# A change to a kernel

A Trainium2 kernel in raw Bass. Each change is traced through the code before it is run; then its result is given, and at the end why.

## The inputs

From the reference program:

~~~python
D_MODEL = 1024
BATCH = 1
SEQ = 1024
DEPTH = 1
MIX_WIDTH = D_MODEL
ATT_WIDTH = MIX_WIDTH // 2
SGU_WIDTH = MIX_WIDTH - ATT_WIDTH
DIFF_HEADS = 4
DIFF_HEAD_DIM = ATT_WIDTH // DIFF_HEADS // 2
DIFF_VALUE_DIM = 2 * DIFF_HEAD_DIM
ROPE_DIM = DIFF_HEAD_DIM // 4
ROPE_THETA = 500000.0
QBLOCK = 128
SGU_GROUPS = 4
SGU_GROUP_WIDTH = SGU_WIDTH // SGU_GROUPS
CHUNK = 128
Q_COLS = DIFF_HEADS * 2 * DIFF_HEAD_DIM
K_COLS = DIFF_HEADS * 2 * DIFF_HEAD_DIM
V_COLS = DIFF_HEADS * DIFF_VALUE_DIM
IN_COLS = Q_COLS + K_COLS + V_COLS + 2 * SGU_WIDTH
N_GROUPS = 4
EXPERTS_PER_GROUP = 8
N_EXPERTS = N_GROUPS * EXPERTS_PER_GROUP
TOP_K_IN_GROUP = 2
D_FF_EXPERT = D_MODEL // 2
RMS_EPS = 1e-6
NEG_INF = -1e30
kernel_name = "hymba_diffattn_sgu_hmoe_layer"
~~~

The reference program's inputs, by name, type and shape:

~~~text
x: float32 [1, 1024, 1024]
positions: int32 [1, 1024]
norm_mix_g: float32 [1, 1024]
w_in: float32 [1, 1024, 2560]
q_norm_g: float32 [1, 64]
k_norm_g: float32 [1, 64]
lambda_q1: float32 [1, 64]
lambda_k1: float32 [1, 64]
lambda_q2: float32 [1, 64]
lambda_k2: float32 [1, 64]
diff_out_norm_g: float32 [1, 128]
sgu_ln_g: float32 [1, 512]
sgu_ln_b: float32 [1, 512]
sgu_w: float32 [1, 4, 128, 128]
sgu_b: float32 [1, 4, 128]
sgu_out_norm_g: float32 [1, 4, 128]
w_out: float32 [1, 1024, 1024]
norm_ffn_g: float32 [1, 1024]
router_group_w: float32 [1, 1024, 4]
router_group_b: float32 [1, 4]
router_expert_w: float32 [1, 1024, 32]
router_expert_b: float32 [1, 32]
expert_w_gate: float32 [1, 32, 1024, 512]
expert_w_up: float32 [1, 32, 1024, 512]
expert_w_down: float32 [1, 32, 512, 1024]
~~~

## The kernel

This version passes the check below. Parts that the changes do not touch are left out, as marked.

~~~python
from contextlib import ExitStack
import numpy as np
import concourse.bass as bass
from concourse import mybir
ALU = mybir.AluOpType
ACT = mybir.ActivationFunctionType
AX = mybir.AxisListType
F32 = mybir.dt.float32
F32R = mybir.dt.float32r
BF16 = mybir.dt.bfloat16
I32 = mybir.dt.int32
P = 128
BANK = 512
KB = 1024
D = 1024
SEQ = 1024
T = SEQ // P
KD = D // P
H = 4
DH = 64
QK = 2 * H
ROPE = DH // 4
HALF = ROPE // 2
THETA = 500000.0
G = 4
WB = 512
NB_IN = 5
EPS = 1e-6
LAMBDA_INIT = 0.2
NEG = -1e30
NG, EG = 4, 8
NE = NG * EG
F = 512
OVER = 2 * SEQ // P - 1
NT = NE + OVER + 2
NTHR = SEQ // P - 1
ROUNDS = ((0, 2), (2, 6), (6, OVER))
EMPTY = 1 << 20
SV, SU, Q, K, V = range(5)
COLUMN = {Q: 0, K: 1, V: 2, SU: 3, SV: 4}
STEPS = NB_IN * KD
CHUNKS = 6
AHEAD = 5
CHUNK = 3 * D * F // CHUNKS // P
PROBS = 3
RAW, RING = 8, 4
def build(nc, x, positions, norm_mix_g, w_in, q_norm_g, k_norm_g, lambda_q1, lambda_k1, lambda_q2,
# ... lines 48 to 51 left out
    with ctx:
        hn2_dram = nc.dram_tensor("hn2_rows", [SEQ, D], F32).ap()
        y_dram = nc.dram_tensor("expert_rows", [2 * SEQ, D], F32).ap()
        base = -(-nc.sbuf_base // 64) * 64
        A = base + 31 * KB
        B = A + 64 * KB
        C = B + 80 * KB
        at_const = [base]
        def place(name, shape, dt, offset):
            return nc.alloc_sbuf_tensor_at(name, shape, dt, offset=offset)
        def const(name, shape, dt):
            size = int(np.prod(shape[1:])) * (2 if dt == BF16 else 4)
            t = place(name, shape, dt, at_const[0])
            at_const[0] += -(-size // 32) * 32
            assert at_const[0] <= A, name
            return t
# ... lines 68 to 104 left out
        sq = const("sq", [P, 2, WB], F32)
        rp = const("rp", [P, 4, QK, HALF], F32)
        nmax = const("nmax", [P, 2 * H * T], F32)
        lsum = const("lsum", [P, H * T, 2], F32)
        linv = const("linv", [P, H * T, 2], F32)
        mixc = const("mixc", [P, H * T], F32)
        hn_hi = place("hn_hi", [P, KD, SEQ], F32R, A)
        hn_lo = place("hn_lo", [P, KD, SEQ], F32R, A + 32 * KB)
        qT = place("qT", [P, H, SEQ], F32, A)
        kT = place("kT", [P, H, SEQ], F32, A + 16 * KB)
        att = place("att", [P, T, WB], F32, A + 32 * KB)
        h = place("h", [P, T, D], F32, A)
        hn2 = place("hn2", [P, 2, D], F32, B + 40 * KB)
        sq2 = place("sq2", [P, D], F32, at_gmix)
        hnT2 = place("hnT2", [P, KD, P], F32, at_ln)
        lg = place("lg", [P, T, NG + NE], F32, at_sq)
        actT_hi = place("actT_hi", [P, F // P, P], F32R, A + 36 * KB)
        actT_lo = place("actT_lo", [P, F // P, P], F32R, A + 52 * KB)
        q = place("q", [P, T, WB], F32, B)
        k = place("k", [P, T, WB], F32, B + 16 * KB)
        v = place("v", [P, T, WB], F32, B + 32 * KB)
        sv = place("sv", [P, T, WB], F32, B + 48 * KB)
        su = place("su", [P, T, WB], F32, B + 64 * KB)
        xin = place("xin", [P, T, D], F32, B + 40 * KB)
        xs = place("xs", [P, 2, D], F32, B + 16 * KB)
        sq1 = place("sq1", [P, D], F32, B + 24 * KB)
        wsm = place("wsm", [P, G, P], F32, B + 32 * KB)
        prob = place("prob", [P, PROBS, 2, SEQ], F32, B)
        probT = place("probT", [P, 2, T, P], F32, B + 48 * KB)
        mix_hi = place("mix_hi", [P, 2, KD, P], F32R, B)
        mix_lo = place("mix_lo", [P, 2, KD, P], F32R, B + 8 * KB)
        w_raw = place("w_raw", [P, RAW, WB], F32, C)
        w_hi = place("w_hi", [P, RING, WB], F32R, C + 16 * KB)
        w_lo = place("w_lo", [P, RING, WB], F32R, C + 24 * KB)
        wo_raw = place("wo_raw", [P, KD, D], F32, C)
        wo_lo = place("wo_lo", [P, KD, D], F32R, C)
        wo_hi = [place(f"wo_hi{kk}", [P, D], F32R, at + 4 * KB * (kk % n)) for kk, (at, n) in
                 enumerate(4 * [(A + 48 * KB, 4)] + 2 * [(B + 24 * KB, 2)] + 2 * [(B + 56 * KB, 2)])]
        ew_raw = place("ew_raw", [P, CHUNKS, CHUNK], F32, B)
        ew_lo = place("ew_lo", [P, CHUNKS, CHUNK], F32R, B)
        ew_hi = place("ew_hi", [P, CHUNKS, CHUNK], F32R, B + CHUNKS * CHUNK * 4)
        xg = place("xg", [P, D], F32, C + 16 * KB)
        xT_hi = place("xT_hi", [P, KD, P], F32R, C + 20 * KB)
        xT_lo = place("xT_lo", [P, KD, P], F32R, A + 48 * KB)
        y = place("y", [P, D], F32, C + 24 * KB)
        gact = place("gact", [P, F], F32, C + 28 * KB)
        hid = place("hid", [P, F], F32, C + 30 * KB)
        yin = place("yin", [P, T, 2, D], F32, B)
        R = A + 38 * KB
        at_r = [R]
        def scratch(name, shape, dt=F32):
            size = int(np.prod(shape[1:])) * (2 if dt == BF16 else 4)
            t = place(name, shape, dt, at_r[0])
            at_r[0] += -(-size // 32) * 32
            assert at_r[0] <= A + 48 * KB, name
            return t
        r8 = {n: scratch(n, [P, T]) for n in ("gmax", "gsum", "pgrp", "grank", "m1", "r1", "m2", "r2", "dm", "e2",
                                                "den", "gate1", "gate2")}
        gd = scratch("gd", [P, T, NG])
        grk = scratch("grk", [P, T, NG])
# ... lines 165 to 198 left out
        PS = [ctx.enter_context(nc.psum_tensor(f"ps{i}", [P, 2 * BANK], F32)) for i in range(4)]
        def bank(i):
            return PS[i // 2][:, BANK * (i % 2):BANK * (i % 2) + BANK]
        def q_bank(t):
            return bank(6 - 2 * (t % 2))
        def k_bank(t):
            return bank(7 - 2 * (t % 2))
        def sem(name):
            return ctx.enter_context(nc.semaphore(name))
# ... lines 208 to 222 left out
        qk_turned, qT_done, kT_done, sg_ready, sg_gated, sg_done = (
            sem(n) for n in ("qk_turned", "qT_done", "kT_done", "sg_ready", "sg_gated", "sg_done"))
        s_ready, max_done, exp_done, a_ready, a_turned, aT_done, o_ready, o_done = (
            sem(n) for n in ("s_ready", "max_done", "exp_done", "a_ready", "a_turned", "aT_done", "o_ready", "o_done"))
        att_done = sem("att_done")
        mix_turned, mix_hi_done, mix_lo_done = sem("mix_turned"), sem("mix_hi_done"), sem("mix_lo_done")
        wo_hi_done, wo_lo_done, mixed = sem("wo_hi_done"), sem("wo_lo_done"), sem("mixed")
        h_ready, ss2_ready, hn2_ready = sem("h_ready"), sem("ss2_ready"), sem("hn2_ready")
        hn2_out = [sem("hn2_out0"), sem("hn2_out1")]
# ... lines 232 to 249 left out
        def w_slice(s):
            c = w_cols[s // KD]
            return w_in[0, (s % KD) * P:(s % KD + 1) * P, c * WB:(c + 1) * WB]
        def expert_chunk(e, c):
            w = (expert_w_gate, expert_w_up, expert_w_down)[c // 2]
            rows = w.shape[2] // 2
            return w[0, bass.ds(e, 1), (c % 2) * rows:(c % 2 + 1) * rows, :].rearrange("o (k p) n -> p (o k) n", p=P)
        def by_row(ew, c):
            return ew[:, c, :].rearrange("p (k n) -> p k n", n=F if c < 4 else D)
        SMALL = [(lng[:, :], sgu_ln_g.broadcast_to([P, WB])), (lnb[:, :], sgu_ln_b.broadcast_to([P, WB])),
                 (gsgu[:, :], sgu_out_norm_g.rearrange("l g d -> l (g d)").broadcast_to([P, WB])),
# ... lines 261 to 272 left out
        def done_groups(u):
            return sum(-(-(w // H + 1) // 4) for w in range(u + 1))
        def more_tiles(engine, tile, first=0):
            for start, end in ROUNDS:
                e = engine.value_load(eidi[0:1, 0, start:start + 1], min_val=0, max_val=NE)
                with engine.If(e < NE):
                    with engine.Fori(first + start, first + end) as o:
                        e = engine.value_load(eidi[0:1, 0, bass.ds(o - first if first else o, 1)], min_val=0,
                                              max_val=NE)
                        with engine.If(e < NE):
                            tile(o)
        norm_at = {12: (su, 0), 13: (att, 0), 14: (su, 1), 16: (att, 1), 17: (su, 2), 18: (att, 2), 19: (su, 3),
                   20: (su, 4), 21: (att, 3), 22: (su, 5), 23: (su, 6), 24: (su, 7), 25: (att, 4), 27: (att, 5),
                   31: (att, 6), 32: (att, 7)}
        normed = list(norm_at.values())
        block = ctx.enter_context(nc.Block())
        @block.sync
# ... lines 290 to 317 left out
            def load_more(o):
                weights = sp.value_load(eidi[0:1, 1, bass.ds(o, 1)], min_val=0, max_val=NE - 1)
                for c in range(CHUNKS):
                    sp.wait_ge(chunk_used, CHUNKS * (NE - 1) + CHUNKS * o + c + 1)
                    sp.dma_start(by_row(ew_raw, c), expert_chunk(weights, c)).then_inc(ew_in[c], 16)
# ... lines 323 to 331 left out
        def _(pool):
            steps = [0]
            def link(ins):
                steps[0] += 1
                ins.then_inc(pool_step, 1)
                pool.wait_ge(pool_step, steps[0])
            pool.memset(onesb[:, :], 1.0).then_inc(made, 1)
# ... lines 339 to 351 left out
            def rstd(dst, src, n):
                link(pool.tensor_scalar(dst, src, 1.0 / n, EPS, ALU.mult, ALU.add))
                return pool.tensor_tensor(dst, dst, half[:, 0:dst.shape[1]], ALU.pow)
# ... lines 355 to 372 left out
            def rotate(n):
# ... lines 374 to 384 left out
                pool.wait_ge(pool_step, steps[0])
                pool.tensor_tensor(x1, rp[:, 0], rp[:, 1], ALU.subtract).then_inc(qk_done, 1)
                pool.tensor_tensor(x2, rp[:, 2], rp[:, 3], ALU.add).then_inc(qk_done, 1)
            pool.wait_ge(sin_done, 2)
# ... lines 389 to 395 left out
            rotate(2 * T - 1)
            for kk in range(KD):
                pool.wait_ge(wo_hi_done, kk + 1)
                pool.tensor_tensor(wo_lo[:, kk, :], wo_raw[:, kk, :], wo_hi[kk][:, :].bitcast(F32), ALU.subtract)\
                    .then_inc(wo_lo_done, 1)
            for i, (m, t) in enumerate(normed):
                mt = m[:, t, :].rearrange("p (g d) -> p g d", d=P)
# ... lines 403 to 407 left out
                if m is su:
                    pool.tensor_tensor(su[:, t, :], su[:, t, :], gsgu[:, :], ALU.mult).then_inc(sg_done, 1)
                else:
                    pool.tensor_tensor(mt, mt, gatt[:, :].unsqueeze(1).broadcast_to([P, H, P]), ALU.mult)\
                        .then_inc(att_done, 1)
# ... lines 413 to 428 left out
            for c in range(AHEAD):
                pool.wait_ge(ew_hi_done, c + 1)
                pool.tensor_tensor(ew_lo[:, c, :], ew_raw[:, c, :], ew_hi[:, c, :].bitcast(F32), ALU.subtract)\
                    .then_inc(ew_lo_done, 1)
            pool.wait_ge(slots_ready, 1)
            last_token, last_row = pool.to_reg(SEQ - 1), pool.to_reg(2 * SEQ - 1)
            def fetch_rows(i, is_set, times):
                pool.tensor_copy(idx1[:, :], slots[:, bass.ds(i, 1), 0]).then_inc(is_set, 1)
                for b in range(2):
                    pool.wait_ge(hn2_out[b], 16 * T // 2)
                pool.wait_ge(is_set, times)
                pool.indirect_dma_start(
                    out=xg[:, :], out_offset=None, in_=hn2_dram,
                    in_offset=bass.IndirectOffsetOnAxis(ap=idx1[:, 0:1], axis=0),
                    bounds_check=last_token, oob_is_err=False).then_inc(rows_in, 16)
# ... lines 444 to 468 left out
        def _(act):
            def copy(dst, src):
                return nc.scalar.activation(dst, src, ACT.Copy)
            def square_x(t):
                act.wait_ge(x_in[t], 16)
                if t:
                    act.wait_ge(ss_ready, t)
                nc.scalar.activation(sq1[:, :], xin[:, t, :], ACT.Square,
                                     accum_out=ss[:, t:t + 1]).then_inc(ss_ready, 1)
            def split_w(s):
                act.wait_ge(w_in_sem[s % RAW], 16 * (s // RAW + 1))
                if s >= RING:
                    act.wait_ge(w_used, s - RING + 1)
                copy(w_hi[:, s % RING, :], w_raw[:, s % RAW, :]).then_inc(w_hi_done, 1)
            for t in range(3):
                square_x(t)
            for t in range(T):
                if t + 3 < T:
                    square_x(t + 3)
                act.wait_ge(x_turned, t + 1)
                copy(hn_hi[:, :, P * t:P * t + P], PS[t % 2][:, :].rearrange("p (k n) -> p k n", n=P))\
                    .then_inc(hn_hi_done, 1)
            for s in range(RING):
# ... lines 492 to 497 left out
            def evacuate(j):
                for t in range(T):
                    if t < T - 1:
                        act.wait_ge(acc_ready, (T - 1) * j + t + 1)
                    else:
                        act.wait_ge(w_used, KD * (j + 1))
                    dst = {SV: sv, SU: su, Q: q, K: k, V: v}[j]
                    nc.scalar.activation(dst[:, t, :], bank(t), ACT.Gelu if j in (SV, SU) else ACT.Copy)\
                        .then_inc(acc_out, 1)
            for s in range(STEPS):
# ... lines 508 to 510 left out
                    split_w(s + RING)
            for t in range(T):
                act.wait_ge(qk_turned, 2 * t + 1)
                copy(qT[:, :, P * t:P * t + P], q_bank(t).rearrange("p (h n) -> p h n", n=P)).then_inc(qT_done, 1)
            def exponentials(u, m):
                n = u // H + 1
                act.wait_ge(max_done, 2 * u + m + 1)
                if u >= PROBS:
                    act.wait_ge(a_turned, done_groups(u - PROBS))
                nc.scalar.activation(prob[:, u % PROBS, m, 0:P * n], PS[(2 * u + m) % 3][:, 0:P * n], ACT.Exp,
                                     bias=nmax[:, 2 * u + m:2 * u + m + 1],
                                     accum_out=lsum[:, u, m:m + 1]).then_inc(exp_done, 1)
            def turned_out(u, group):
                w = min(4, u // H + 1 - 4 * group)
                act.wait_ge(a_turned, done_groups(u - 1) + group + 1)
                if u >= 2:
                    act.wait_ge(o_ready, u - 1)
                copy(probT[:, u % 2, 4 * group:4 * group + w, :],
                     bank(6)[:, 0:P * w].rearrange("p (k n) -> p k n", n=P)).then_inc(aT_done, 1)
            def sum_squares(i):
                m, t = normed[i]
                if m is su:
                    act.wait_ge(sg_gated, 2 * G if t >= T // 2 else G)
                else:
                    act.wait_ge(o_done, H * (t + 1))
                act.wait_ge(inv_done, max(2 * T, 2 * T + i - 1))
                for g in range(H):
                    nc.scalar.activation(sq[:, i % 2, P * g:P * g + P], m[:, t, P * g:P * g + P], ACT.Square,
                                         accum_out=sums[:, i % 2, g:g + 1]).then_inc(sums_done, 1)
            act.wait_ge(wo_in, 16)
            exponentials(0, 0)
            exponentials(0, 1)
            for u in range(H * T):
                if u + 1 < H * T:
                    exponentials(u + 1, 0)
                turned_out(u, 0)
                if u + 1 < H * T:
                    exponentials(u + 1, 1)
                if u >= H * T // 2:
                    turned_out(u, 1)
                if u < KD:
                    copy(wo_hi[u][:, :], wo_raw[:, u, :]).then_inc(wo_hi_done, 1)
                if u in norm_at:
                    sum_squares(list(norm_at).index(u))
            sum_squares(2 * T - 1)
            def upper_mixed(t):
                act.wait_ge(mix_turned, t + 1)
                copy(mix_hi[:, t % 2, :, :], PS[0][:, :].rearrange("p (k n) -> p k n", n=P))\
                    .then_inc(mix_hi_done, 1)
            def second_norm(t):
                act.wait_ge(h_ready, 2 * t + 2)
                if t:
                    act.wait_ge(ss2_ready, t)
                nc.scalar.activation(sq2[:, :], h[:, t, :], ACT.Square,
                                     accum_out=ss2[:, t:t + 1]).then_inc(ss2_ready, 1)
            def norm_out(t):
                act.wait_ge(hn2_ready, t + 1)
                act.dma_start(hn2_dram[P * t:P * t + P, :], hn2[:, t % 2, :]).then_inc(hn2_out[t % 2], 16)
                act.wait_ge(h_turned, t + 1)
                if t:
                    act.wait_ge(logits, t)
                copy(hnT2[:, :, :], PS[1][:, :].rearrange("p (k n) -> p k n", n=P)).then_inc(hT_done, 1)
            upper_mixed(0)
            for t in range(T + 1):
                if t:
                    second_norm(t - 1)
                if t + 1 < T:
                    upper_mixed(t + 1)
                if t:
                    norm_out(t - 1)
            def split_chunks(i, chunks):
                for c in chunks:
                    act.wait_ge(ew_in[c], 16 * i + 16)
                    copy(ew_hi[:, c, :], ew_raw[:, c, :]).then_inc(ew_hi_done, 1)
            def turn_rows(i):
                act.wait_ge(rows_turned, i + 1)
                copy(xT_hi[:, :, :], PS[1][:, :].rearrange("p (k n) -> p k n", n=P)).then_inc(xT_hi_done, 1)
            def tile(i, ahead):
                act.wait_ge(chunk_used, CHUNKS * i + 2)
                nc.scalar.activation(gact[:, :], bank(0), ACT.Silu).then_inc(silu_done, 1)
                split_chunks(i, range(AHEAD, CHUNKS))
                act.wait_ge(hid_turned, i + 1)
                copy(actT_hi[:, :, :], bank(4).rearrange("p (k n) -> p k n", n=P)).then_inc(actT_hi_done, 1)
                turn_rows(i + 1)
                if ahead:
                    split_chunks(i + 1, range(AHEAD - 1))
                act.wait_ge(chunk_used, CHUNKS * i + CHUNKS)
                act.wait_ge(idx2_set, i + 1)
                copy(y[:, 0:BANK], bank(6)).then_inc(ya_done, 1)
                if ahead:
                    split_chunks(i + 1, range(AHEAD - 1, AHEAD))
            act.wait_ge(mixed, 2 * T)
# ... lines 603 to 612 left out
            def one_more(o):
                split_chunks(o + NE, range(AHEAD))
                tile(o + NE, False)
            more_tiles(act, one_more)
        @block.vector
        def _(dve):
            steps = [0]
            def link(ins):
                steps[0] += 1
                ins.then_inc(dve_step, 1)
                dve.wait_ge(dve_step, steps[0])
            def residual(t, b):
                if b == 0:
                    dve.wait_ge(hx_in[t], 16)
                dve.wait_ge(mixed, 2 * t + b + 1)
                dst = h[:, t, BANK * b:BANK * b + BANK]
                dve.tensor_tensor(dst, bank(4 + b), dst, ALU.add).then_inc(h_ready, 1)
            def take_logits(t):
                dve.wait_ge(logits, t + 1)
                dve.tensor_tensor(lg[:, t, :], bank(6 + t % 2)[:, 0:NG + NE], rbias[:, :], ALU.add).then_inc(lg_done, 1)
            dve.wait_ge(gmix_in, 16)
            def scale_x(t):
                dve.wait_ge(rs_ready, t + 1)
                if t >= 2:
                    dve.wait_ge(x_turned, t - 1)
                dve.scalar_tensor_tensor(out=xs[:, t % 2, :], in0=xin[:, t, :], scalar=rs[:, t:t + 1],
                                         in1=gmix[:, :], op0=ALU.mult, op1=ALU.mult).then_inc(xs_ready, 1)
            def lower(dst, turned, hi, t):
                return dve.tensor_tensor(dst[:, :, P * t:P * t + P],
                                         turned.rearrange("p (k n) -> p k n", n=P),
                                         hi[:, :, P * t:P * t + P].bitcast(F32), ALU.subtract)
            scale_x(0)
            for t in range(T):
                if t + 1 < T:
                    scale_x(t + 1)
                dve.wait_ge(hn_hi_done, t + 1)
                lower(hn_lo, PS[t % 2][:, :], hn_hi, t).then_inc(hn_lo_done, 1)
            def split_w(s):
                dve.wait_ge(w_hi_done, s + 1)
                dve.tensor_tensor(w_lo[:, s % RING, :], w_raw[:, s % RAW, :], w_hi[:, s % RING, :].bitcast(F32),
                                  ALU.subtract).then_inc(w_lo_done, 1)
            for s in range(RING):
                split_w(s)
# ... lines 656 to 661 left out
            ROUND = 1.5 * 2.0 ** 23
# ... lines 663 to 665 left out
            link(dve.tensor_scalar(turns, turns, ROUND, None, ALU.add))
            link(dve.tensor_scalar(turns, turns, ROUND, None, ALU.subtract))
            for c in (T1, T2, float(np.float32(T3))):
                link(dve.scalar_tensor_tensor(out=a0, in0=turns, scalar=-c, in1=a0, op0=ALU.mult, op1=ALU.add))
            LIM = 3.1415925
# ... lines 671 to 677 left out
            dve.wait_ge(lam_exp, 1)
            link(dve.tensor_tensor(lam[:, 4:5], lam[:, 3:4], lam[:, 2:3], ALU.subtract))
            link(dve.tensor_scalar(lam[:, 5:6], lam[:, 4:5], -LAMBDA_INIT, None, ALU.add))
            dve.wait_ge(ws_turned, 1)
            dve.tensor_copy(wsT[:, :, :], bank(7).rearrange("p (g n) -> p g n", n=P)).then_inc(ws_out, 1)
            def layer_norm(t):
                dve.wait_ge(acc_out, T * SV + t + 1)
                if t:
                    dve.wait_ge(mv_ready, t)
                link(dve.bn_stats(stat[:, :], sv[:, t, :]))
                dve.bn_aggr(mv[:, t, :], stat[:, :]).then_inc(mv_ready, 1)
            def item(n):
                return (q, k)[n // T][:, n % T, :].rearrange("p (g d) -> p g d", d=DH)
            def norm_sums(n):
                dve.wait_ge(acc_out, T * Q + n + 1)
                if n >= 2:
                    dve.wait_ge(inv_done, n - 1)
                if n:
                    dve.wait_ge(sums_done, n)
                link(dve.tensor_tensor(sq[:, 0, :], item(n), item(n), ALU.mult))
                dve.reduce_sum(sums[:, n % 2, :], sq[:, 0, :].rearrange("p (g d) -> p g d", d=DH), AX.X)\
                    .then_inc(sums_done, 1)
            def scale(n):
                dve.wait_ge(inv_done, n + 1)
                link(dve.tensor_tensor(item(n), item(n), inv[:, n % 2, :].unsqueeze(2).broadcast_to([P, QK, DH]),
                                       ALU.mult))
                dve.tensor_tensor(item(n), item(n), (gq, gk)[n // T][:, :].unsqueeze(1).broadcast_to([P, QK, DH]),
                                  ALU.mult).then_inc(scaled, 1)
# ... lines 706 to 719 left out
                c0, g = T // 2 * (i // G), i % G
                dve.wait_ge(sg_ready, i + 1)
                dst = su[:, c0:c0 + T // 2, P * g:P * g + P]
                dve.scalar_tensor_tensor(out=dst, in0=bank(i % 6).rearrange("p (c d) -> p c d", d=P),
                                         scalar=bs[:, g:g + 1], in1=dst, op0=ALU.add, op1=ALU.mult)\
                    .then_inc(sg_gated, 1)
            for t in range(T):
                dve.wait_ge(qk_turned, 2 * t + 2)
                dve.tensor_copy(kT[:, :, P * t:P * t + P], k_bank(t).rearrange("p (h n) -> p h n", n=P))\
                    .then_inc(kT_done, 1)
            def maximum(u, m):
                n = u // H + 1
                dve.wait_ge(s_ready, 2 * u + m + 1)
                dve.tensor_reduce(nmax[:, 2 * u + m:2 * u + m + 1], PS[(2 * u + m) % 3][:, 0:P * n], AX.X, ALU.max,
                                  negate=True).then_inc(max_done, 1)
            def combine(u):
                n = u // H + 1
                dve.wait_ge(exp_done, 2 * u + 2)
                link(dve.reciprocal(linv[:, u, :], lsum[:, u, :]))
                link(dve.scalar_tensor_tensor(out=mixc[:, u:u + 1], in0=lsum[:, u, 0:1], scalar=lam[:, 5:6],
                                              in1=linv[:, u, 1:2], op0=ALU.mult, op1=ALU.mult))
                dve.scalar_tensor_tensor(out=prob[:, u % PROBS, 0, 0:P * n], in0=prob[:, u % PROBS, 1, 0:P * n],
                                         scalar=mixc[:, u:u + 1], in1=prob[:, u % PROBS, 0, 0:P * n],
                                         op0=ALU.mult, op1=ALU.add).then_inc(a_ready, 1)
            def head_out(u):
                t, hd = u // H, u % H
                dve.wait_ge(o_ready, u + 1)
                dve.tensor_scalar(att[:, t, P * hd:P * hd + P], bank(7)[:, 0:P], linv[:, u, 0:1], None, ALU.mult)\
                    .then_inc(o_done, 1)
            maximum(0, 0)
            maximum(0, 1)
            maximum(1, 0)
            for u in range(H * T):
                if u + 1 < H * T:
                    maximum(u + 1, 1)
                combine(u)
                if u + 2 < H * T:
                    maximum(u + 2, 0)
                if u >= 2:
                    head_out(u - 2)
            head_out(H * T - 2)
            head_out(H * T - 1)
            def lower_mixed(t):
                dve.wait_ge(mix_hi_done, t + 1)
                dve.tensor_tensor(mix_lo[:, t % 2, :, :], PS[0][:, :].rearrange("p (k n) -> p k n", n=P),
                                  mix_hi[:, t % 2, :, :].bitcast(F32), ALU.subtract).then_inc(mix_lo_done, 1)
            def second_norm(t):
                dve.wait_ge(rs2_ready, t + 1)
                if t >= 2:
                    dve.wait_ge(hn2_out[t % 2], 16 * (t // 2))
                    dve.wait_ge(h_turned, t - 1)
                dve.scalar_tensor_tensor(out=hn2[:, t % 2, :], in0=h[:, t, :], scalar=rs2[:, t:t + 1],
                                         in1=gffn[:, :], op0=ALU.mult, op1=ALU.mult).then_inc(hn2_ready, 1)
            lower_mixed(0)
            for t in range(T + 1):
                if t:
                    residual(t - 1, 1)
                if t + 1 < T:
                    lower_mixed(t + 1)
                if t:
                    second_norm(t - 1)
                if t < T:
                    residual(t, 0)
                if t >= 2:
                    take_logits(t - 2)
            take_logits(T - 1)
            dve.wait_ge(lg_done, T)
            dve.wait_ge(rtab, 5)
            R8 = {n: m[:, :] for n, m in r8.items()}
            def over(m, shape):
                return m.unsqueeze(2).broadcast_to(shape)
            gs, es = [P, T, NG], [P, T, NE]
            link(dve.tensor_reduce(R8["gmax"], lg[:, :, 0:NG], AX.X, ALU.max))
            dve.tensor_tensor(gd[:, :, :], lg[:, :, 0:NG], over(R8["gmax"], gs), ALU.subtract).then_inc(gd_ready, 1)
            dve.wait_ge(gd_ready, 1)
            link(dve.scalar_tensor_tensor(out=grk[:, :, :], in0=gd[:, :, :], scalar=0.0,
                                          in1=revg[:, :].unsqueeze(1).broadcast_to(gs),
                                          op0=ALU.is_equal, op1=ALU.mult))
            link(dve.tensor_reduce(R8["grank"], grk[:, :, :], AX.X, ALU.max))
            link(dve.tensor_tensor(pen[:, :, :], grk[:, :, :], over(R8["grank"], gs), ALU.is_equal))
            link(dve.tensor_scalar(pen[:, :, :], pen[:, :, :], -1.0, -NEG, ALU.add, ALU.mult))
            link(dve.tensor_tensor(ev[:, :, :].rearrange("p t (g e) -> p t g e", e=EG),
                                   lg[:, :, NG:].rearrange("p t (g e) -> p t g e", e=EG),
# ... lines 803 to 812 left out
            dve.tensor_tensor(cnt[:, :, :], oh1[:, :, :], oh2[:, :, :], ALU.add).then_inc(cnt_ready, 1)
            dve.tensor_tensor(R8["dm"], R8["m2"], R8["m1"], ALU.subtract).then_inc(dm_ready, 1)
            dve.wait_ge(counted, 1)
            link(dve.tensor_copy(total[:, :], bank(7)[:, 0:NE]))
# ... lines 817 to 826 left out
            all_over = before
            link(dve.tensor_tensor(offs[:, :], all_over, nover[:, :], ALU.subtract))
            link(dve.tensor_tensor(offs[:, :], offs[:, :], ecol, ALU.subtract))
            link(dve.tensor_scalar(offs[:, :], offs[:, :], float(NE - 1), float(P), ALU.add, ALU.mult))
            pos = bank(6)[:, 0:T * NE].rearrange("p (t e) -> p t e", e=NE)
# ... lines 832 to 877 left out
            def split_chunks(i, chunks):
                for c in chunks:
                    dve.wait_ge(ew_hi_done, CHUNKS * i + c + 1)
                    dve.tensor_tensor(ew_lo[:, c, :], ew_raw[:, c, :], ew_hi[:, c, :].bitcast(F32), ALU.subtract)\
                        .then_inc(ew_lo_done, 1)
            def turn_rows(i):
                dve.wait_ge(xT_hi_done, i + 1)
                dve.tensor_tensor(xT_lo[:, :, :], PS[1][:, :].rearrange("p (k n) -> p k n", n=P),
                                  xT_hi[:, :, :].bitcast(F32), ALU.subtract).then_inc(xT_lo_done, 1)
            def tile(i, ahead):
                split_chunks(i, range(AHEAD, CHUNKS))
# ... lines 889 to 892 left out
                dve.tensor_tensor(actT_lo[:, :, :], bank(4).rearrange("p (k n) -> p k n", n=P),
                                  actT_hi[:, :, :].bitcast(F32), ALU.subtract).then_inc(actT_lo_done, 1)
                turn_rows(i + 1)
                if ahead:
# ... lines 897 to 906 left out
            def one_more(o):
                split_chunks(o + NE, range(AHEAD))
                tile(o + NE, False)
# ... lines 910 to 918 left out
        def _(pe):
            pe.wait_ge(made, 5)
            def turn(dst, src, n=KD):
                for b in range(n):
                    ins = pe.transpose(dst[:, P * b:P * b + P], src[:, P * b:P * b + P], ident[:, :])
                return ins
            for t in range(T):
                pe.wait_ge(xs_ready, t + 1)
                if t >= 2:
                    pe.wait_ge(hn_lo_done, t - 1)
                turn(PS[t % 2][:, :], xs[:, t % 2, :]).then_inc(x_turned, 1)
            pe.wait_ge(ws_masked, 1)
            for g in range(G):
                ins = pe.transpose(bank(7)[:, P * g:P * g + P], wsm[:, g, :], ident[:, :])
            ins.then_inc(ws_turned, 1)
            pe.wait_ge(hn_lo_done, T)
            def project(s, hi, lo):
                j, kk = s // KD, s % KD
                pe.wait_ge(w_lo_done, s + 1)
                for t in range(T):
                    if kk == 0 and j:
                        pe.wait_ge(acc_out, T * (j - 1) + t + 1)
                    if s == 0 and t == 7:
                        pe.wait_ge(ws_out, 1)
                    rows = slice(P * t, P * t + P)
                    w = w_hi[:, s % RING, :]
                    pe.matmul(bank(t), lo[:, kk, rows], w, start=(kk == 0), stop=False)
                    pe.matmul(bank(t), hi[:, kk, rows], w_lo[:, s % RING, :], start=False, stop=False)
                    ins = pe.matmul(bank(t), hi[:, kk, rows], w, start=False, stop=(kk == KD - 1))
                    if kk == KD - 1 and t < T - 1:
                        ins.then_inc(acc_ready, 1)
                ins.then_inc(w_used, 1)
            for s in range(STEPS):
                project(s, hn_hi, hn_lo)
            pe.wait_ge(sv_done, T)
            for i in range(2 * G):
                c0, g = T // 2 * (i // G), i % G
                if i < 6:
                    pe.wait_ge(acc_out, T * (NB_IN - 1) + i + 1)
                else:
                    pe.wait_ge(sg_gated, i - 5)
                pe.matmul(bank(i % 6).rearrange("p (c d) -> p c d", d=P), wsT[:, g, :],
# ... lines 961 to 973 left out
            pe.wait_ge(sg_gated, 2 * G)
            def scores(u, m):
                t, hd, w = u // H, u % H, 2 * u + m
                n = P * (t + 1)
                if w >= 3:
                    pe.wait_ge(exp_done, w - 2)
                half = slice(DH * m, DH * m + DH)
                for c0 in range(0, n, BANK):
                    c1 = min(n, c0 + BANK)
                    pe.matmul(PS[w % 3][:, c0:c1], qT[half, hd, P * t:P * t + P], kT[half, hd, c0:c1],
                              start=True, stop=(c1 < n))
                pe.matmul(PS[w % 3][:, n - P:n], identb[:, :], causal[:, :], start=False, stop=True)\
                    .then_inc(s_ready, 1)
            def turn_weights(u, group):
                pe.wait_ge(a_ready, u + 1)
                before = done_groups(u - 1) + group
                if before:
                    pe.wait_ge(aT_done, before)
                turn(bank(6), prob[:, u % PROBS, 0, BANK * group:], min(4, u // H + 1 - 4 * group))\
                    .then_inc(a_turned, 1)
            def values(u):
                n, hd = u // H + 1, u % H
                if u:
                    pe.wait_ge(o_done, u)
                pe.wait_ge(aT_done, done_groups(u))
                for b in range(n):
                    ins = pe.matmul(bank(7)[:, 0:P], probT[:, u % 2, b, :], v[:, b, P * hd:P * hd + P],
                                    start=(b == 0), stop=(b == n - 1))
                ins.then_inc(o_ready, 1)
            for u in range(2):
                for m in range(2):
                    scores(u, m)
            for u in range(H * T):
                for group in range(2):
                    if u + 2 < H * T:
                        scores(u + 2, group)
                    if group <= u // H // 4:
                        turn_weights(u, group)
                if u:
                    values(u - 1)
            values(H * T - 1)
            def product(dst, hi, lo, w_hi, w_lo, first, last):
                pe.matmul(dst, hi, w_hi, start=first, stop=False)
                pe.matmul(dst, hi, w_lo, start=False, stop=False)
                return pe.matmul(dst, lo, w_hi, start=False, stop=last)
            def turn_mixed(t):
                pe.wait_ge(att_done, t + 1)
                pe.wait_ge(sg_done, t + 1)
                if t:
                    pe.wait_ge(mix_lo_done, t)
                turn(PS[0][:, 0:BANK], att[:, t, :], H)
                turn(PS[0][:, BANK:], su[:, t, :], G).then_inc(mix_turned, 1)
            def project_out(t, b):
                pe.wait_ge(mix_lo_done, t + 1)
                if t:
                    pe.wait_ge(h_ready, 2 * t - 1 + b)
                cols = slice(BANK * b, BANK * b + BANK)
                for kk in range(KD):
                    ins = product(bank(4 + b), mix_hi[:, t % 2, kk, :], mix_lo[:, t % 2, kk, :], wo_hi[kk][:, cols],
                                  wo_lo[:, kk, cols], kk == 0, kk == KD - 1)
                ins.then_inc(mixed, 1)
            def turn_normed(t):
                pe.wait_ge(hn2_ready, t + 1)
                if t:
                    pe.wait_ge(hT_done, t)
                turn(PS[1][:, :], hn2[:, t % 2, :]).then_inc(h_turned, 1)
            def router_logits(t):
                pe.wait_ge(hT_done, t + 1)
                if t >= 2:
                    pe.wait_ge(lg_done, t - 1)
                for b in range(KD):
                    ins = pe.matmul(bank(6 + t % 2)[:, 0:NG + NE], hnT2[:, b, :], router[:, b, :],
                                    start=(b == 0), stop=(b == KD - 1))
                ins.then_inc(logits, 1)
            pe.wait_ge(exp_done, 2 * H * T)
            pe.wait_ge(o_done, H * T)
            pe.wait_ge(wo_lo_done, KD)
            turn_mixed(0)
            for t in range(T + 1):
                if t + 1 < T:
                    turn_mixed(t + 1)
                if t < T:
                    project_out(t, 0)
                if t:
                    turn_normed(t - 1)
                if t < T:
                    project_out(t, 1)
                if t:
                    router_logits(t - 1)
            pe.wait_ge(cnt_ready, 1)
            flat = cnt[:, :, :].rearrange("p t e -> p (t e)")
            pe.matmul(bank(6)[:, 0:T * NE], earlier[:, :], flat, start=True, stop=False)
            for t in range(T):
                if t + 1 < T:
                    later = [P, T - 1 - t, NE]
                    pe.matmul(bank(6)[:, NE * (t + 1):NE * T].rearrange("p (t e) -> p t e", e=NE), onesb[:, :],
                              cnt[:, t:t + 1, :].broadcast_to(later), start=False, stop=(t == T - 2))
                ins = pe.matmul(bank(7)[:, 0:NE], onesb[:, :], cnt[:, t, :], start=(t == 0), stop=(t == T - 1))
            ins.then_inc(counted, 1)
            pe.wait_ge(hot_ready, 3)
            for ct in range(2 * T):
                ins = pe.matmul(bank(5)[:, 0:2 * NT], hot_row[:, ct, :],
                                entries[:, ct, :, :].rearrange("p v n -> p (v n)"), start=(ct == 0),
                                stop=(ct == 2 * T - 1))
            ins.then_inc(table_ready, 1)
            def turn_rows(i, part):
                if part == 0:
                    pe.wait_ge(rows_in, 16 * i + 16)
                cols = slice(BANK * part, BANK * part + BANK)
                ins = turn(PS[1][:, cols], xg[:, cols], KD // 2)
                if part:
                    ins.then_inc(rows_turned, 1)
            def tile(i):
                pe.wait_ge(xT_lo_done, i + 1)
                for side in range(2):
                    for kk in range(KD):
                        c, row = 2 * side + kk // (KD // 2), kk % (KD // 2)
                        if row == 0:
                            pe.wait_ge(ew_lo_done, CHUNKS * i + c + 1)
                        ins = product(bank(side), xT_hi[:, kk, :], xT_lo[:, kk, :], by_row(ew_hi, c)[:, row, :],
                                      by_row(ew_lo, c)[:, row, :], kk == 0, kk == KD - 1)
                        if row == KD // 2 - 1:
                            ins.then_inc(chunk_used, 1)
                turn_rows(i + 1, 0)
                pe.wait_ge(hid_done, i + 1)
                turn(bank(4), hid[:, :], F // P).then_inc(hid_turned, 1)
                turn_rows(i + 1, 1)
                pe.wait_ge(actT_hi_done, i + 1)
                for kk in range(F // P):
                    c, row = 4 + kk // 2, kk % 2
                    if row == 0:
                        pe.wait_ge(ew_lo_done, CHUNKS * i + c + 1)
                    for b in range(2):
                        cols = slice(BANK * b, BANK * b + BANK)
                        for w in (ew_hi, ew_lo):
                            pe.matmul(bank(6 + b), actT_hi[:, kk, :], by_row(w, c)[:, row, cols],
                                      start=(kk == 0 and w is ew_hi), stop=False)
                pe.wait_ge(actT_lo_done, i + 1)
                for kk in range(F // P):
                    for b in range(2):
                        ins = pe.matmul(bank(6 + b), actT_lo[:, kk, :],
                                        by_row(ew_hi, 4 + kk // 2)[:, kk % 2, BANK * b:BANK * b + BANK],
                                        start=False, stop=(kk == F // P - 1))
                    if kk % 2:
                        ins.then_inc(chunk_used, 1)
            pe.wait_ge(lg_done, T)
            pe.wait_ge(slots_ready, 1)
# ... lines 1121 to 1126 left out
_INS = ["x", "positions", "norm_mix_g", "w_in", "q_norm_g", "k_norm_g", "lambda_q1", "lambda_k1", "lambda_q2",
# ... lines 1128 to 1130 left out
def kernel(**inputs):
# ... lines 1132 to 1137 left out
    for name in _INS:
        a = _np.ascontiguousarray(inputs[name])
        arrays[f"in_{name}"] = a
        args.append(nc.dram_tensor(f"in_{name}", a.shape, _mybir.dt.from_np(a.dtype), kind="ExternalInput").ap())
    args.append(nc.dram_tensor("out_0", (1, SEQ, D), F32, kind="ExternalOutput").ap())
# ... lines 1143 to 1146 left out
~~~

## The check

Each version is built for the chip and then run in the instruction-level simulator with its race detector on. The run must end, and the outputs must be finite and agree with the reference within bounds. A version can fail by a data race, a semaphore race, a deadlock, NaN or inf, wrong values, a read of memory that it has not written, or a refusal by the build. The simulator fills memory that was never written with NaN and refuses most reads of bytes that still belong to an earlier tile.

## Change 1, to the kernel above

~~~diff
--- before.py
+++ after.py
@@ -131,8 +131,8 @@
         wsm = place("wsm", [P, G, P], F32, B + 32 * KB)
         prob = place("prob", [P, PROBS, 2, SEQ], F32, B)
         probT = place("probT", [P, 2, T, P], F32, B + 48 * KB)
-        mix_hi = place("mix_hi", [P, 2, KD, P], F32R, B)
-        mix_lo = place("mix_lo", [P, 2, KD, P], F32R, B + 8 * KB)
+        mix_hi = [place(f"mix_hi{i}", [P, KD, P], F32R, B + 16 * (1 - i) * KB) for i in range(2)]
+        mix_lo = [place(f"mix_lo{i}", [P, KD, P], F32R, B + (16 * (1 - i) + 4) * KB) for i in range(2)]
         w_raw = place("w_raw", [P, RAW, WB], F32, C)
         w_hi = place("w_hi", [P, RING, WB], F32R, C + 16 * KB)
         w_lo = place("w_lo", [P, RING, WB], F32R, C + 24 * KB)
@@ -537,12 +537,18 @@
                 for g in range(H):
                     nc.scalar.activation(sq[:, i % 2, P * g:P * g + P], m[:, t, P * g:P * g + P], ACT.Square,
                                          accum_out=sums[:, i % 2, g:g + 1]).then_inc(sums_done, 1)
+            def upper_mixed(t):
+                act.wait_ge(mix_turned, t + 1)
+                copy(mix_hi[t % 2][:, :, :], PS[0][:, :].rearrange("p (k n) -> p k n", n=P))\
+                    .then_inc(mix_hi_done, 1)
             act.wait_ge(wo_in, 16)
             exponentials(0, 0)
             exponentials(0, 1)
             for u in range(H * T):
                 if u + 1 < H * T:
                     exponentials(u + 1, 0)
+                else:
+                    upper_mixed(0)
                 turned_out(u, 0)
                 if u + 1 < H * T:
                     exponentials(u + 1, 1)
@@ -553,10 +559,6 @@
                 if u in norm_at:
                     sum_squares(list(norm_at).index(u))
             sum_squares(2 * T - 1)
-            def upper_mixed(t):
-                act.wait_ge(mix_turned, t + 1)
-                copy(mix_hi[:, t % 2, :, :], PS[0][:, :].rearrange("p (k n) -> p k n", n=P))\
-                    .then_inc(mix_hi_done, 1)
             def second_norm(t):
                 act.wait_ge(h_ready, 2 * t + 2)
                 if t:
@@ -570,7 +572,6 @@
                 if t:
                     act.wait_ge(logits, t)
                 copy(hnT2[:, :, :], PS[1][:, :].rearrange("p (k n) -> p k n", n=P)).then_inc(hT_done, 1)
-            upper_mixed(0)
             for t in range(T + 1):
                 if t:
                     second_norm(t - 1)
@@ -746,6 +747,10 @@
                 dve.wait_ge(o_ready, u + 1)
                 dve.tensor_scalar(att[:, t, P * hd:P * hd + P], bank(7)[:, 0:P], linv[:, u, 0:1], None, ALU.mult)\
                     .then_inc(o_done, 1)
+            def lower_mixed(t):
+                dve.wait_ge(mix_hi_done, t + 1)
+                dve.tensor_tensor(mix_lo[t % 2][:, :, :], PS[0][:, :].rearrange("p (k n) -> p k n", n=P),
+                                  mix_hi[t % 2][:, :, :].bitcast(F32), ALU.subtract).then_inc(mix_lo_done, 1)
             maximum(0, 0)
             maximum(0, 1)
             maximum(1, 0)
@@ -755,14 +760,12 @@
                 combine(u)
                 if u + 2 < H * T:
                     maximum(u + 2, 0)
+                if u == H * T - 1:
+                    lower_mixed(0)
                 if u >= 2:
                     head_out(u - 2)
             head_out(H * T - 2)
             head_out(H * T - 1)
-            def lower_mixed(t):
-                dve.wait_ge(mix_hi_done, t + 1)
-                dve.tensor_tensor(mix_lo[:, t % 2, :, :], PS[0][:, :].rearrange("p (k n) -> p k n", n=P),
-                                  mix_hi[:, t % 2, :, :].bitcast(F32), ALU.subtract).then_inc(mix_lo_done, 1)
             def second_norm(t):
                 dve.wait_ge(rs2_ready, t + 1)
                 if t >= 2:
@@ -770,7 +773,6 @@
                     dve.wait_ge(h_turned, t - 1)
                 dve.scalar_tensor_tensor(out=hn2[:, t % 2, :], in0=h[:, t, :], scalar=rs2[:, t:t + 1],
                                          in1=gffn[:, :], op0=ALU.mult, op1=ALU.mult).then_inc(hn2_ready, 1)
-            lower_mixed(0)
             for t in range(T + 1):
                 if t:
                     residual(t - 1, 1)
@@ -1000,10 +1002,33 @@
                     ins = pe.matmul(bank(7)[:, 0:P], probT[:, u % 2, b, :], v[:, b, P * hd:P * hd + P],
                                     start=(b == 0), stop=(b == n - 1))
                 ins.then_inc(o_ready, 1)
+            def product(dst, hi, lo, w_hi, w_lo, first, last):
+                pe.matmul(dst, hi, w_hi, start=first, stop=False)
+                pe.matmul(dst, hi, w_lo, start=False, stop=False)
+                return pe.matmul(dst, lo, w_hi, start=False, stop=last)
+            def turn_mixed(t):
+                pe.wait_ge(att_done, t + 1)
+                pe.wait_ge(sg_done, t + 1)
+                if t:
+                    pe.wait_ge(mix_lo_done, t)
+                turn(PS[0][:, 0:BANK], att[:, t, :], H)
+                turn(PS[0][:, BANK:], su[:, t, :], G).then_inc(mix_turned, 1)
+            def project_out(t, b):
+                pe.wait_ge(mix_lo_done, t + 1)
+                if t:
+                    pe.wait_ge(h_ready, 2 * t - 1 + b)
+                cols = slice(BANK * b, BANK * b + BANK)
+                for kk in range(KD):
+                    ins = product(bank(4 + b), mix_hi[t % 2][:, kk, :], mix_lo[t % 2][:, kk, :], wo_hi[kk][:, cols],
+                                  wo_lo[:, kk, cols], kk == 0, kk == KD - 1)
+                ins.then_inc(mixed, 1)
             for u in range(2):
                 for m in range(2):
                     scores(u, m)
             for u in range(H * T):
+                if u == H * T - 1:
+                    pe.wait_ge(exp_done, 2 * H * T)
+                    turn_mixed(0)
                 for group in range(2):
                     if u + 2 < H * T:
                         scores(u + 2, group)
@@ -1011,27 +1036,9 @@
                         turn_weights(u, group)
                 if u:
                     values(u - 1)
+            pe.wait_ge(wo_lo_done, KD)
+            project_out(0, 0)
             values(H * T - 1)
-            def product(dst, hi, lo, w_hi, w_lo, first, last):
-                pe.matmul(dst, hi, w_hi, start=first, stop=False)
-                pe.matmul(dst, hi, w_lo, start=False, stop=False)
-                return pe.matmul(dst, lo, w_hi, start=False, stop=last)
-            def turn_mixed(t):
-                pe.wait_ge(att_done, t + 1)
-                pe.wait_ge(sg_done, t + 1)
-                if t:
-                    pe.wait_ge(mix_lo_done, t)
-                turn(PS[0][:, 0:BANK], att[:, t, :], H)
-                turn(PS[0][:, BANK:], su[:, t, :], G).then_inc(mix_turned, 1)
-            def project_out(t, b):
-                pe.wait_ge(mix_lo_done, t + 1)
-                if t:
-                    pe.wait_ge(h_ready, 2 * t - 1 + b)
-                cols = slice(BANK * b, BANK * b + BANK)
-                for kk in range(KD):
-                    ins = product(bank(4 + b), mix_hi[:, t % 2, kk, :], mix_lo[:, t % 2, kk, :], wo_hi[kk][:, cols],
-                                  wo_lo[:, kk, cols], kk == 0, kk == KD - 1)
-                ins.then_inc(mixed, 1)
             def turn_normed(t):
                 pe.wait_ge(hn2_ready, t + 1)
                 if t:
@@ -1039,20 +1046,18 @@
                 turn(PS[1][:, :], hn2[:, t % 2, :]).then_inc(h_turned, 1)
             def router_logits(t):
                 pe.wait_ge(hT_done, t + 1)
+                if t == 0:
+                    pe.wait_ge(o_done, H * T)
                 if t >= 2:
                     pe.wait_ge(lg_done, t - 1)
                 for b in range(KD):
                     ins = pe.matmul(bank(6 + t % 2)[:, 0:NG + NE], hnT2[:, b, :], router[:, b, :],
                                     start=(b == 0), stop=(b == KD - 1))
                 ins.then_inc(logits, 1)
-            pe.wait_ge(exp_done, 2 * H * T)
-            pe.wait_ge(o_done, H * T)
-            pe.wait_ge(wo_lo_done, KD)
-            turn_mixed(0)
             for t in range(T + 1):
                 if t + 1 < T:
                     turn_mixed(t + 1)
-                if t < T:
+                if 0 < t < T:
                     project_out(t, 0)
                 if t:
                     turn_normed(t - 1)
~~~

### Trace

1. The hunks, in order.
   - `mix_hi` and `mix_lo` become two-element lists. Index 0 gets B+16..20 KB and B+20..24 KB. Index 1 gets B..4 KB and B+4..8 KB.
   - Activation queue: `upper_mixed` is defined earlier, and `upper_mixed(0)` runs at u=31 before `turned_out(31, 0)`. It reads PS[0] and uses `mix_turned` and `mix_hi_done`.
   - Vector queue: `lower_mixed(0)` runs at u=31 after `combine(31)` and before `head_out(29)`.
   - PE queue: `exp_done` 64 and `turn_mixed(0)` come at the start of u=31. `wo_lo_done` 8 and `project_out(0, 0)` come before `values(31)`.
   - The `o_done` 32 wait moves from before the mixing into `router_logits(0)`, and the main loop skips `project_out(0, 0)`.

2. Placement arithmetic. One [P, 8, 128] fp32 tile is 4 KB per partition. A `prob` slot is 2·1024·4 = 8 KB: slot 0 is B..8, slot 1 is B+8..16, slot 2 is B+16..24. Since 29%3=2, 30%3=0 and 31%3=1, mix 0 lies on the slot of u=29 and mix 1 on the slot of u=30. The slot of u=31 is untouched by both. `wo_hi` 4 and 5 start at B+24, `v` at B+32 and `probT` at B+48, so none is overlapped.

3. Can `upper_mixed(0)` overwrite weights of u=29 still in use? It waits for `mix_turned` 1, incremented by the last transpose of `turn_mixed(0)`. PE issued `turn_weights(29, 0)` and `(29, 1)` before that, and the Trainium skill's TensorE page says matmuls start and complete in program order. Those turns waited for `a_ready` 30, which follows `combine(29)`, which waited for `exp_done` 60. Every writer and reader of slot 2 is therefore finished. `lower_mixed(0)` waits for `mix_hi_done` 1 and inherits the same chain.

4. Can mix 1 hit slot 0? `upper_mixed(1)` needs `mix_turned` 2, and `turn_mixed(1)` is issued after the whole attention loop, so after `turn_weights(30, 1)`. `combine(30)` precedes through `a_ready` 31. Ordered.

5. PS[0] at the early transposes. Scores use PS[w % 3]: w=61 takes PS[1], w=62 PS[2], w=63 PS[0]. `turn_mixed(0)` writes banks 0 and 1, last read by `maximum(31, 1)` and `exponentials(31, 1)`. The added `pe.wait_ge(exp_done, 2 * H * T)` asks for 64. The 64th increment is `exponentials(31, 1)`, which itself waited for `max_done` 64. Both readers are covered.

6. Does that wait close a cycle? Activation at u=30 runs `exponentials(31, 0)`, `turned_out(30, 0)`, then `exponentials(31, 1)`. The second needs `turn_weights(30, 0)`, issued by PE in u=30. The third needs `max_done` 64 from Vector's u=30 trip, hence `s_ready` 64 from PE's u=29 trip. `values(29)` in PE's u=30 trip needs `o_done` 29, from `head_out(28)` in Vector's u=30 trip, whose `o_ready` 29 is `values(28)` in PE's u=29 trip. Nothing waits on PE's u=31 trip, so 64 arrives.

7. Do `att_done` 1 and `sg_done` 1 arrive? `norm_at` gives (su, 0) at u=12 and (att, 0) at u=13. The Activation squares for both are long issued, and Pool's preceding `wo_lo` loop needs only `wo_hi_done` 8, produced through u=7. The Pool lines between squares and final multiply are partly left out, but the printed Activation inputs do not depend on u=31. First items are tiles 0 of each tensor, so the counts name the right data.

8. The u=31 trip. PE: `turn_mixed(0)`, then `turn_weights(31, 0)` needing `a_ready` 32 and aT_done through u=30. `combine(31)` precedes `lower_mixed(0)` on Vector, and `turned_out(30, 1)` precedes `upper_mixed(0)` on Activation, so both arrive. `turned_out(31, 0)` follows `upper_mixed(0)`, which needs only the earlier transposes. `turn_weights(31, 1)` then gets its `aT_done`. `values(30)` needs `o_done` 30 from `head_out(29)`, after `lower_mixed(0)`, whose own input is complete. No cycle.

9. `project_out(0, 0)` waits for `mix_lo_done` 1 and writes bank 4, the low half of PS[2]. Its last attention user is w=62, exponentiated before `exp_done` reached 64. `wo_lo_done` 8 comes just before, and implies all `wo_hi` copies. `values(31)` needs `o_done` 31: `head_out(30)` waits only for `o_ready` 31 from `values(30)`. It writes bank 7 and reads `probT` and `v`, separate from the projection.

10. What did the moved `o_done` 32 wait protect? Bank 5 in `project_out(0, 1)` is covered by `exp_done`. `turn_normed(0)` writes PS[1], also covered. Bank 6 in `router_logits(0)` was last read by `turned_out(31, 1)`, covered by `aT_done` inside `values(31)`. Bank 7 in `router_logits(1)` was read by `head_out(31)`, and the new wait at t=0 stands ahead of it. `hn2` at B+40..48 overlays `v`: its first write needs `h_ready` 2, hence `mixed` 2 from `project_out(0, 1)`, issued after `values(31)`. Closed.

11. Steady state. At t=1, `turn_mixed(2)` follows `project_out(0, 1)` on PE, so `upper_mixed(2)` overwrites index 0 after its reads. At t=6, `turn_mixed(7)` follows `project_out(5, 1)`. PS[0] reuse waits for `mix_lo_done` t. `mixed` still runs 1, 2, 3 up to 16 in the order (0,0), (0,1), (1,0), because only the issue place of the first changed. `residual(0, 0)` finds `mixed` 1 and `residual(0, 1)` finds 2.

12. SBUF users on the sync queue. `ew_raw` chunk 2 is B+16..24 KB, now shared with mix 0; previously the mix tiles lay only on chunks 0 and 1. The first expert loads and their waits are left out. A load of chunk 2 released by the end of attention alone would collide; one released by `mixed` would not. The printed lines do not settle it. The load into `h` (A..32 KB) touches neither mix tile.

13. Operands: the listed tiles are indexed `[t % 2][:, kk, :]` with shapes [P, P], still F32R beside F32R weights, and every printed use is converted. Helpers are defined before their first call, and `product` stays visible to the expert tile.

14. Forecast: no fault in the printed lines. The riskiest new access is `turn_mixed(0)` into PS[0] inside the attention loop, closed by `pe.wait_ge(exp_done, 2 * H * T)`. The slot 2 overlay is closed by PE order behind `mix_turned`. The remaining doubt is the unprinted wait of the chunk 2 load.

Verdict before the run: it passes the check (chance of passing: 79 in 100).

### Result

The version passed the check.

## Why change 1 passed

A near version failed with a data race:

~~~text
RaceCondition: Single-core race (core 0)
WRITE(mix_lo_113) without proper synchronization with prior op READ(prob_110) which is PE instruction #1533, but this WRITE is only synchronized with PE instructions through #1532.
Prior Instruction I-5793 :  PE Matmult wait:S[aT_done]>=46 out=[dt.float32@ps3_set:[[1024, 128], [1, 128]]] in=[dt.float32@ident_49_set:[[128, 128], [1, 128]], dt.float32@prob_110_set+2048:[[6144, 128], [1, 128]]] start_tensor_calc=True stop_tensor_calc=True is_transpose=True tile_size=(128, 128) tile_position=(0, 0) 
[cut]
~~~

From that version to this one:

~~~diff
--- before.py
+++ after.py
@@ -132,6 +132,6 @@
         prob = place("prob", [P, PROBS, 2, SEQ], F32, B)
         probT = place("probT", [P, 2, T, P], F32, B + 48 * KB)
-        mix_hi = place("mix_hi", [P, 2, KD, P], F32R, B)
-        mix_lo = place("mix_lo", [P, 2, KD, P], F32R, B + 8 * KB)
+        mix_hi = [place(f"mix_hi{i}", [P, KD, P], F32R, B + 16 * (1 - i) * KB) for i in range(2)]
+        mix_lo = [place(f"mix_lo{i}", [P, KD, P], F32R, B + (16 * (1 - i) + 4) * KB) for i in range(2)]
         w_raw = place("w_raw", [P, RAW, WB], F32, C)
         w_hi = place("w_hi", [P, RING, WB], F32R, C + 16 * KB)
@@ -540,5 +540,5 @@
             def upper_mixed(t):
                 act.wait_ge(mix_turned, t + 1)
-                copy(mix_hi[:, t % 2, :, :], PS[0][:, :].rearrange("p (k n) -> p k n", n=P))\
+                copy(mix_hi[t % 2][:, :, :], PS[0][:, :].rearrange("p (k n) -> p k n", n=P))\
                     .then_inc(mix_hi_done, 1)
             act.wait_ge(wo_in, 16)
@@ -750,6 +750,6 @@
             def lower_mixed(t):
                 dve.wait_ge(mix_hi_done, t + 1)
-                dve.tensor_tensor(mix_lo[:, t % 2, :, :], PS[0][:, :].rearrange("p (k n) -> p k n", n=P),
-                                  mix_hi[:, t % 2, :, :].bitcast(F32), ALU.subtract).then_inc(mix_lo_done, 1)
+                dve.tensor_tensor(mix_lo[t % 2][:, :, :], PS[0][:, :].rearrange("p (k n) -> p k n", n=P),
+                                  mix_hi[t % 2][:, :, :].bitcast(F32), ALU.subtract).then_inc(mix_lo_done, 1)
             maximum(0, 0)
             maximum(0, 1)
@@ -1020,5 +1020,5 @@
                 cols = slice(BANK * b, BANK * b + BANK)
                 for kk in range(KD):
-                    ins = product(bank(4 + b), mix_hi[:, t % 2, kk, :], mix_lo[:, t % 2, kk, :], wo_hi[kk][:, cols],
+                    ins = product(bank(4 + b), mix_hi[t % 2][:, kk, :], mix_lo[t % 2][:, kk, :], wo_hi[kk][:, cols],
                                   wo_lo[:, kk, cols], kk == 0, kk == KD - 1)
                 ins.then_inc(mixed, 1)
~~~

Early mixing lets `lower_mixed(0)` write while PE still has u=31's weights to turn. PE issues `turn_mixed(0)` before `turn_weights(31, 0)`, so `mix_turned` 1, and `mix_hi_done` 1 behind it, cover PE only up to the last mixing transpose.

In the near version, `mix_lo` stood at `B + 8 * KB`. Its tile 0 was B+8..12 KB, the m=0 half of `prob` slot 1, and 31 % 3 = 1.

The message shows this read. `prob_110_set+2048` is 2048 fp32 elements, or 8 KB, so slot 1. `aT_done` 46 is `done_groups(30)` = 16 + 15·2, the wait of `turn_weights(31, 0)`. The write was ordered only through PE #1532, and the read is #1533.

The passing version uses `B + (16 * (1 - i) + 4) * KB`, and `mix_hi` likewise, so mix 0 fills B+16..24 KB, slot 2 of u=29. Those turns precede `turn_mixed(0)` on PE, and the TensorE page gives program-order completion. Mix 1 takes slot 0 of u=30 and is written only after `turn_mixed(1)`, issued after the loop.

The original kernel kept the old places safely because `turn_mixed(0)` followed `values(H * T - 1)`. The deciding rule, from message and code: an overlay's write needs a semaphore chain that covers the old bytes' last reader, where that reader is compute on another engine.

On a chip. No chip run of this version is shown, and a pass in the simulator leaves that open.

The trace in hindsight. The forecast was right. Steps 2 and 3 decided it: mix 0 lies on u=29's slot, and that slot's readers stand ahead of `turn_mixed(0)` on PE. Steps 4 and 5 close mix 1 and PS[0] correctly. 

Step 7 rests partly on left-out Pool lines. Step 12 leaves open the load of `ew_raw` chunk 2 (2048 elements, 8 KB, so B+16..24 KB), since the sync queue's waits are not printed. The pass settles both for the simulated run, but does not show which wait protects chunk 2. The trace weighed the new places but did not say that the old ones would race with `turn_weights(31, 0)`.

To carry over. When work is hoisted into a loop that rotates buffer slots, map each overlaid tile to the iteration that owns its slot. Check that this iteration's last reader is compute issued on the same engine before the compute instruction whose semaphore releases the overlay's write, or that the releasing instruction's engine has first waited for that reader's completion.
